# A change to a kernel

A Trainium2 kernel in raw Bass. Each change is traced through the code before it is run; then its result is given, and at the end why.

## The inputs

From the reference program:

~~~python
D_MODEL = 1024
BATCH = 1
SEQ = 256
DEPTH = 1
DEC_BATCH = 8
DEC_SEQ = 4
PAST_LEN = 256
PAGE_SIZE = 128
HEAD_DIM = 64
N_MIXERS = 4
MIX_W = D_MODEL
GROUP_W = MIX_W // N_MIXERS
H_A = GROUP_W // HEAD_DIM
H_B = GROUP_W // HEAD_DIM
H_C = GROUP_W // HEAD_DIM
H_D = GROUP_W // HEAD_DIM
LORA_W = 64
LORA_A = 64
LORA_G = 128
A_PROJ = 3 * GROUP_W + LORA_W + LORA_A + LORA_G
B_PROJ = 3 * GROUP_W + H_B
C_PROJ = 2 * GROUP_W
D_PROJ = 3 * GROUP_W
IN_W = A_PROJ + B_PROJ + C_PROJ + D_PROJ
IN_SPLITS = (A_PROJ, A_PROJ + B_PROJ, A_PROJ + B_PROJ + C_PROJ)
CHUNK = 128
Q_BLOCK = 128
DIL_PATTERNS = ((128, 1), (512, 4), (2048, 16))
DIL_MAX_WINDOW = 2048
N_MEM = 256
CA_HEADS = 4
CA_HEAD_DIM = D_MODEL // CA_HEADS
CA_W = CA_HEADS * CA_HEAD_DIM
PEER_HEADS = 8
PEER_DK = 256
N_KEYS = 128
N_EXPERTS = N_KEYS * N_KEYS
PEER_TOPK = 16
PEER_BLOCK = 128
FORGET_BIAS = 3.0
NORM_EPS = 1e-6
GN_EPS = 64e-5
NEG_INF = -1e30
kernel_name = "hybrid_rwkv7_fox_sgu_dilated_peer_step"
~~~

The reference program's inputs, by name, type and shape:

~~~text
x_prompt: float32 [1, 256, 1024]
x_sample: float32 [8, 4, 1024]
mem_prompt: float32 [1, 256, 1024]
state_a_wkv: float32 [1, 8, 4, 64, 64]
state_a_shift: float32 [1, 8, 1024]
cache_b_k: float32 [1, 20, 128, 4, 64]
cache_b_v: float32 [1, 20, 128, 4, 64]
cache_b_logf: float32 [1, 20, 128, 4]
cache_d_k: float32 [1, 8, 256, 4, 64]
cache_d_v: float32 [1, 8, 256, 4, 64]
cache_mem_k: float32 [1, 8, 256, 4, 256]
cache_mem_v: float32 [1, 8, 256, 4, 256]
page_table: int32 [8, 2]
norm_g: float32 [1, 3, 1024]
w_in: float32 [1, 1024, 3076]
b_f: float32 [1, 4]
a_mu: float32 [1, 1024]
a_w0: float32 [1, 256]
a_w2: float32 [1, 64, 256]
a_a0: float32 [1, 256]
a_a2: float32 [1, 64, 256]
a_g2: float32 [1, 128, 256]
a_kk: float32 [1, 256]
a_ka: float32 [1, 256]
a_rk: float32 [1, 4, 64]
a_lnw: float32 [1, 256]
a_lnb: float32 [1, 256]
c_lng: float32 [1, 256]
c_lnb: float32 [1, 256]
c_ws: float32 [1, 4, 128, 128]
c_bs: float32 [1, 4, 128]
out_g: float32 [1, 1024]
w_out: float32 [1, 1024, 1024]
ca_mem_g: float32 [1, 1024]
ca_wq: float32 [1, 1024, 1024]
ca_wk: float32 [1, 1024, 1024]
ca_wv: float32 [1, 1024, 1024]
ca_wo: float32 [1, 1024, 1024]
peer_wq: float32 [1, 1024, 2048]
peer_keys: float32 [1, 8, 2, 128, 128]
peer_u: float32 [1, 16384, 1024]
peer_v: float32 [1, 16384, 1024]
final_g: float32 [1024]
~~~

## The kernel

This version passes the check below. Parts that the changes do not touch are left out, as marked.

~~~python
from contextlib import ExitStack
import concourse.bass as bass
import numpy as np
from concourse import mybir
ALU = mybir.AluOpType
ACT = mybir.ActivationFunctionType
F32 = mybir.dt.float32
I32 = mybir.dt.int32
U32 = mybir.dt.uint32
X = mybir.AxisListType.X
P = 128
D = 1024
KC = D // P
T = 256
B, Q = 8, 4
TS = B * Q
N = T + TS
TILES = [(0, P), (P, P), (T, TS)]
HD = 64
PAST = 256
PAGE = 128
# ... lines 22 to 28 left out
BLOCKS = (
# ... lines 30 to 34 left out
    + [("w_out", 256 * i, 256, "T") for i in range(4)]
    + [("ca_wq", 256 * i, 256, "F") for i in range(4)]
    + [("ca_wo", 256 * i, 256, "T") for i in range(4)]
    + [("peer_wq", 256 * i, 256, "F") for i in range(8)]
# ... lines 39 to 44 stand in the diff
WCOLS = 260
BQ, BK, CU, DQ, DK = 8, 10, 12, 14, 16
# ... lines 47 to 49 left out
    for b, (name, c0, n, form) in enumerate(BLOCKS):
# ... lines 51 to 56 left out
UNITS, LAST = linear_units()
ADDS = ("w_out", "ca_wo")
# ... lines 59 to 99 left out
        mult = sum(((off >= 0) & (off <= w) & (off % d == 0)) * 1.0 for w, d in DIL)
# ... lines 101 to 112 left out
    where, at = {}, 0
# ... lines 114 to 125 left out
class Steps:
# ... lines 127 to 129 left out
    def sem(self, name):
        if name not in self.sems:
            self.sems[name] = self.new(name)
            self.order.setdefault(name, [])
        return self.sems[name]
    def inc(self, name, step=None):
        s = self.sem(name)
        self.order[name].append(step)
        return s, 1
    def at(self, name, step):
        s = self.sem(name)
        order = self.known.get(name)
        return s, 1 if order is None else order.index(step) + 1
    def now(self, name):
        return self.sem(name), len(self.order[name])
def sbuf_map(nc):
    m = {}
    at = [(nc.sbuf_base + 63) // 64 * 64]
    places = {}
    def put(name, *shape, dt=F32, rows=P):
        size = int(np.prod(shape)) * 4
        places[name] = at[0]
        m[name] = nc.alloc_sbuf_tensor_at(name, [rows, *shape], dt, offset=at[0])
        at[0] += (size + 63) // 64 * 64
        return m[name]
    put("const", CONST.shape[1])
    put("cols", NCOLS)
    put("xT", KC, N)
    put("W", RING, KC, WCOLS)
    put("YT", KC, N)
# ... lines 160 to 165 stand in the diff
    put("xm", 2, D)
    norms_end = at[0]
    at[0] = base
    put("hT", 18, N)
    put("hTok", 3, TW)
    at[0] = max(at[0], norms_end)
# ... lines 172 to 203 left out
    end, at[0] = at[0], mix
# ... lines 205 to 212 left out
    put("sg", 2, P)
    put("QB", 2, B, 2, 32)
    put("SS", 2, PAST + TS)
# ... lines 216 to 224 stand in the diff
    at[0] = mix2
    assert at[0] <= nc.sbuf_usable_end, at[0]
    at[0] = max(at[0], end)
    at[0] = base
# ... lines 229 to 232 left out
    peer = at[0]
# ... lines 234 to 243 left out
    at[0] = peer
# ... lines 245 to 267 left out
    at[0] = places["YT"]
    put("qPa", KC, N)
    at[0] = places["const"] + 4 * CONST_AT["m_ab"][0]
# ... lines 271 to 273 left out
def build(nc, io, steps_known=None):
    ctx = ExitStack()
    with ctx:
        S = Steps(lambda n: ctx.enter_context(nc.semaphore(n)), steps_known)
        M = sbuf_map(nc)
        PS = ctx.enter_context(nc.psum_tensor("ps", [P, 8, 512], F32))
# ... lines 280 to 282 left out
def program(nc, io, S, M, PS, block):
    inc, at, now = S.inc, S.at, S.now
    def cst(name, rows=P, cols=None):
        a, n = CONST_AT[name]
        return M["const"][0:rows, a:a + (cols or n)]
# ... lines 288 to 293 left out
    xT, W, YT, stat, stage = M["xT"], M["W"], M["YT"], M["stat"], M["stage"]
    hT, hTok = M["hT"], M["hTok"]
    ident = cst("ident")
    lw, aa, gg, kk, kp, bh, kh, t1, KR = (M[k] for k in ("lw", "aa", "gg", "kk", "kp", "bh", "kh", "t1", "KR"))
    dlt, lora = M["dlt"], M["lora"]
    Gc, Pp, Pi, t2 = (dlt[:, 2 * j:2 * j + 2, :] for j in range(4))
    TOK, WA, U0, U0n, YLT, Y0 = (M[k] for k in ("TOK", "WA", "U0", "U0n", "YLT", "Y0"))
# ... lines 301 to 310 stand in the diff
        + [s for h in range(1, 7) for s in (("lin", 33 + h), ("score", h))] + [("score", 7), ("peer", 0)])
    X1, XN, gr, hX, QX, MK, MV, MR, SCx, PTx, SSx, PTy, softx = (
        M[k] for k in ("X1", "XN", "gr", "hX", "QX", "MK", "MV", "MR", "SCx", "PTx", "SSx", "PTy", "softx"))
# ... lines 314 to 317 left out
    def x_of_block(b):
        return "xT" if b < 12 or 24 <= b < 28 or b >= 32 else "xmT" if b < 20 else "YT"
    def peer_tiles():
        return ((0, 0, 8), (1, 8, 8), (2, 16, 2))
    AUNITS = [(BQ, BK, TBV, 2, h, qb) for h in range(4) for qb in range(2)] \
        + [(DQ, DK, TDV, 6, h, qb) for h in range(4) for qb in range(2)]
    NA = len(AUNITS)
    SC, PT, LFU, lf, soft = (M[k] for k in ("SC", "PT", "LFU", "lf", "soft"))
    KTB, VB, KTD, VD, VL, QB, SS, PTs = (M[k] for k in ("KTB", "VB", "KTD", "VD", "VL", "QB", "SS", "PTs"))
# ... lines 327 to 342 left out
        return M[name][0:m].rearrange("p a b -> p (a b)")[:, 0:4 * m].rearrange("p (a b) -> p a b", a=4)
    XB, XV, XU = (M[k][0:TS].rearrange("p a b -> p (a b)").rearrange("p (b f) -> p b f", b=B)
# ... lines 345 to 350 stand in the diff
    @block.sync
    def _(sp):
        sp.dma_start(M["x"][:, 0, :], io["x_all"][0:P, :]).then_inc(S.sem("x0_in"), 16)
        sp.dma_start(M["cols"][:], io["cols"]).then_inc(S.sem("cols_in"), 16)
        sp.dma_start(M["const"][:], io["const"]).then_inc(S.sem("const_in"), 16)
        sp.dma_start(M["x"][:, 1, :], io["x_all"][P:T, :]).then_inc(S.sem("x1_in"), 16)
# ... lines 357 to 362 stand in the diff
                sp.wait_ge(S.sem("pe_lin"), LAST[b - RING])
            sp.dma_start(W[:, b % RING, :, 0:n], io[name].rearrange("(k p) n -> p k n", p=P)[:, :, c0:c0 + n])\
                .then_inc(S.sem(f"w{b % RING}_in"), 16)
# ... lines 366 to 370 left out
        sp.dma_start(M["shift"][:], io["shift"]).then_inc(S.sem("rwp_in"), 16)
        sp.dma_start(S0T[:], io["s0T"]).then_inc(S.sem("rwp_in"), 16)
        for a, n, name in ((0, GW, "c_lng"), (GW, GW, "c_lnb"), (2 * GW, 4, "b_f")):
            sp.dma_start(M["rows"][:, a:a + n], io[name].to_broadcast([P, n])).then_inc(S.sem("rows_in"), 16)
        for b in range(3, 20):
            load_block(b)
        sp.wait_ge(*at("act_lin", ("unit", LAST[11])))
        n_out = 0
        for name, src in (("o_bk", hT[:, BK:BK + 2, :]), ("o_dk", hT[:, DK:DK + 2, :]),
                          ("o_tok0", hTok[:, 0, :]), ("o_tok1", hTok[:, 1, :]), ("o_tok2", hTok[0:TS, 2, :])):
            sp.dma_start(io[name], src).then_inc(S.sem("out_sp"), 16)
# ... lines 382 to 388 left out
        sp.wait_ge(*at("dve_y", "a"))
# ... lines 390 to 396 stand in the diff
        sp.dma_start(io["o_lf"], lf[:]).then_inc(S.sem("out_sp"), 16)
        sp.wait_ge(*at("dve_sg", ("v", 2)))
        sp.dma_start(io["o_cv"], VL[0:TS, 2, :]).then_inc(S.sem("out_sp"), 16)
        for b in range(20, 23):
            load_block(b)
# ... lines 402 to 404 left out
        for t, (t0, m) in enumerate(TILES):
            sp.dma_start(X1[0:m, t, :], io["x_all"][t0:t0 + m, :]).then_inc(S.sem("X1_in"), 16)
        for r in range(3):
            sp.dma_start(gr[:, r, :], io["gains"][r:r + 1, :].to_broadcast([P, D])).then_inc(S.sem("gr_in"), 16)
# ... lines 409 to 412 left out
        for i in range(2 * B):
# ... lines 414 to 416 left out
            sp.dma_start(MR[:, i % 4, :], io["mk_s" if i < B else "mv_s"][i % B]).then_inc(S.sem(f"mr{i % 4}_in"), 16)
# ... lines 418 to 426 left out
        for t, (t0, m) in enumerate(TILES):
            sp.wait_ge(*at("dve_fin", ("y", t)))
            sp.dma_start(io["o_y"][t0:t0 + m, :], X1[0:m, t, :]).then_inc(S.sem("out_sp"), 16)
        sp.wait_ge(S.sem("out_sp"), 16 * (n_out + 8))
# ... lines 431 to 437 stand in the diff
                    pe.wait_ge(*at("dve_xT", npose[0] - 6))
                for j in range(4):
                    k = 4 * half + j
                    ins = tr(xpose_bank(npose[0])[:, j * P:j * P + m], src[0:m, k * P:(k + 1) * P], ident[0:m, 0:m])
                ins.then_inc(*inc(done, npose[0]))
                npose[0] += 1
        pe.wait_ge(S.sem("const_in"), 16)
# ... lines 445 to 472 stand in the diff
            ins.then_inc(*inc("pe_rw", "lora_w"))
# ... lines 474 to 480 left out
        def headsum(src, bank, step):
            for c in range(2):
# ... lines 483 to 492 stand in the diff
        def rw_tile(t):
            t0, m = TILES[t]
# ... lines 495 to 500 stand in the diff
                pe.wait_ge(*at("act_rw", ("y0", t - 1)))
            for j, src in enumerate((KR[:, :, 0, :], bh, kh, vT)):
# ... lines 503 to 505 left out
            ins.then_inc(*inc("pe_rw", ("tok", t)))
# ... lines 507 to 511 left out
            for i, par, c, h, ph in heads():
                ins = mm(PS[0:m, 2 + par, c * 2 * m:(c + 1) * 2 * m], bh[ph, c, t0:t0 + m],
                         KR[ph, c, 0:2, t0:t0 + m], start=True, stop=True)
            ins.then_inc(*inc("pe_rw", ("x1", t)))
            for i, par, c, h, ph in heads():
# ... lines 517 to 522 stand in the diff
                         bh[ph, c, t0:t0 + m], start=True, stop=True)
            ins.then_inc(*inc("pe_rw", ("x3", t)))
            def four(bank, lhs, rhs, step):
                for i in range(4):
# ... lines 527 to 532 stand in the diff
                pe.wait_ge(*at("act_rw", ("P2", t)))
# ... lines 534 to 560 stand in the diff
                mm(PS[0:m, 6, hs(h)], R(i), TOK[0:m, 0, hs(h)], start=True, stop=True)
# ... lines 562 to 567 stand in the diff
            ins.then_inc(*inc("pe_rw", ("u0", t)))
# ... lines 569 to 580 left out
            for cc in range(4):
# ... lines 582 to 590 left out
                ins.then_inc(*inc("pe_rw", ("mn", t, cc)))
        def rw_scan():
            pe.wait_ge(*at("dve_rw", ("mn", 1)))
# ... lines 594 to 599 stand in the diff
                             start=True, stop=True)
                ins.then_inc(*inc("pe_rw", ("st", n)))
        def rw_sample():
            hs = lambda h: slice(h * HD, (h + 1) * HD)
            pe.wait_ge(*at("dve_rw", ("T", 2)))
# ... lines 605 to 624 left out
        def rw_out():
# ... lines 626 to 641 left out
        def attn():
            for s in range(NA + 2):
                if s < NA:
                    u = s
                    qc, kc, _, _, h, qb = AUNITS[u]
# ... lines 647 to 661 left out
                    ins.then_inc(*inc("pe_at", ("sc", u)))
# ... lines 663 to 668 stand in the diff
                    ins.then_inc(*inc("pe_at", ("pt", u)))
                if s >= 2:
                    u = s - 2
                    _, _, vc, _, h, qb = AUNITS[u]
                    pe.wait_ge(*at("act_at", ("pt", u)))
# ... lines 674 to 678 left out
                                 start=kt == 0, stop=kt == qb, skip_group_check=True)
# ... lines 680 to 685 stand in the diff
                if t == 2:
# ... lines 687 to 692 left out
        def sattn():
            for g, (kc, vc) in enumerate(((BK, TBV), (DK, TDV))):
                ps = PS[:, 2 + g, :]
                if g == 0:
                    pe.wait_ge(*at("dve_sg", ("y", 2)))
                    pe.wait_ge(*at("pool_sa", "q"))
                    pe.wait_ge(*at("dve_sa", "lfn"))
                    pe.wait_ge(S.sem("gath_in"), 16 * 16)
# ... lines 701 to 715 left out
            for g in range(2):
                pe.wait_ge(*at("dve_sa", ("p", g)))
                for kt in range(2):
                    tr(PS[:, 4 + g, kt * P:(kt + 1) * P], SS[:, g, kt * P:(kt + 1) * P], ident)
                tr(PS[0:TS, 4 + g, 2 * P:3 * P], SS[:, g, PAST:], ident).then_inc(*inc("pe_sa", ("pt", g)))
            for g, vc in enumerate((TBV, TDV)):
                pe.wait_ge(*at("act_sa", ("pt", g)))
                pe.wait_ge(S.sem("gv_in" if g == 0 else "dv_in"), 16 * 16 if g == 0 else 16)
# ... lines 724 to 733 left out
        def gnorm():
            for g in range(4):
                pe.wait_ge(*at("act_gn", ("sq", g)))
                if g == 0:
                    pe.wait_ge(*at("act_sa", ("pt", 1)))
# ... lines 739 to 741 left out
        def norm(i):
# ... lines 743 to 753 left out
        def cross(_):
            nu = len(CUNITS)
            for s in range(nu + 2):
                if s < nu:
                    h, qb = CUNITS[s]
                    if s == 0:
                        pe.wait_ge(*at("act_lin", ("unit", LAST[27])))
# ... lines 761 to 768 left out
                if 1 <= s <= nu:
                    u = s - 1
                    pe.wait_ge(*at("dve_cx", ("p", u)))
                    if u >= 2:
                        pe.wait_ge(*at("act_cx", ("pt", u - 2)))
                    for kt in range(2):
                        ins = tr(PS[:, 4 + u % 2, kt * P:(kt + 1) * P], SCx[:, u % 2, kt * P:(kt + 1) * P], ident)
                    ins.then_inc(*inc("pe_cx", ("pt", u)))
                if s >= 2:
                    u = s - 2
                    h, qb = CUNITS[u]
                    pe.wait_ge(*at("act_cx", ("pt", u)))
# ... lines 781 to 790 left out
        def scross(_):
            pe.wait_ge(*at("pool_cx", "q"))
            for b in range(B):
                rows = slice(32 * (b // 2), 32 * (b // 2) + 32)
                pe.wait_ge(S.sem(f"mr{b % 4}_in"), 16 * (b // 4 + 1))
# ... lines 796 to 805 left out
            for b in range(B):
                pe.wait_ge(S.sem(f"mr{b % 4}_in"), 16 * ((b + B) // 4 + 1))
# ... lines 808 to 821 left out
        def score(h):
# ... lines 823 to 826 left out
            pe.wait_ge(*at("act_lin", ("unit", LAST[32 + h])))
# ... lines 828 to 835 left out
        def peer(_):
            pe.wait_ge(S.sem("act_s"), NIT)
            residual([2])
            def rounds(t, it, j):
                for k in range(TOPK):
                    pe.wait_ge(S.sem(f"v{k % NR}_in"), (it * (TOPK // NR) + k // NR + 1) * 16)
# ... lines 842 to 855 left out
            for half in range(2):
# ... lines 857 to 874 stand in the diff
                attn()
            elif stage_name == "sgu":
                sgu()
            elif stage_name == "sattn":
# ... lines 879 to 887 left out
            elif stage_name == "rw_tile":
# ... lines 889 to 896 left out
    def _(act):
        A = nc.scalar.activation
        act.wait_ge(S.sem("const_in"), 16)
        for i, (kind, t) in enumerate(NORMS0):
            m = rows_of(kind, t)
            act.wait_ge(S.sem(f"{kind}{t}_in"), 16)
# ... lines 903 to 906 left out
        for i, (kind, t) in enumerate(NORMS0):
            m = rows_of(kind, t)
# ... lines 909 to 920 stand in the diff
                if name == "w_in" and t is None:
                    j = c0 // P if c0 < 1536 else (c0 - 1796) // P + CU if c0 < 2052 else (c0 - 2308) // P + DQ
                    dst = hT[:, j, :]
                    scale = HD ** -0.5 if j in (BQ, BQ + 1, DQ, DQ + 1) else 1.0
                elif name == "ca_wq":
                    dst, scale = hX[:, c0 // P, :], 256 ** -0.5
                elif name == "peer_wq":
                    dst = qP(c0 // P)
                elif name == "w_in":
                    m = TILES[t][1]
                    off = {1536: TBV, 2052: TCV, 2820: TDV}[c0]
                    dst, src = hTok[0:m, t, off:off + nn], PS[0:m, u % 2, 0:nn]
                else:
                    k = u - LAST[11]
                    dst, src = stage[:, k % 2, :], PS[:, u % 2, 0:256]
                    if k >= 2:
                        act.wait_ge(S.sem(f"out_stage{k % 2}"), 16 * (k // 2))
                ins = A(dst, src, ACT.Copy, scale=scale)
                ins.then_inc(*inc("act_lin", ("unit", u + 1)))
                if 12 <= b < 20:
                    act.wait_ge(*at("act_lin", ("unit", u + 1)))
# ... lines 942 to 950 stand in the diff
                    ins = A(dst[:, c, :], PS[:, bank + c, 0:N], ACT.Sigmoid, bias=col(name, c))
                ins.then_inc(*inc("act_rw", step))
# ... lines 953 to 970 stand in the diff
            A(TOK[0:m, 0, :], PS[0:m, 6, 0:GW], ACT.Copy)
# ... lines 972 to 988 stand in the diff
            act.wait_ge(*at("pe_rw", ("y0", t)))
# ... lines 990 to 995 stand in the diff
            act.wait_ge(*at("pe_rw", "var"))
            A(t2, PS[:, 2:4, 0:N], ACT.Sqrt, scale=1.0 / HD, bias=cst("eps")[:, 1:2]).then_inc(*inc("act_rw", "yrs"))
        def log_forget():
            act.wait_ge(*at("dve_lf", "x"))
            for step, src, dst, kw in (("abs", 0, 12, {}), ("exp", 12, 12, {"scale": -1.0}), ("ln", 12, 12, {"bias": 1.0})):
                f = {"abs": ACT.Abs, "exp": ACT.Exp, "ln": ACT.Ln}[step]
                A(soft[:, dst:dst + 12], soft[:, src:src + 12], f, **kw).then_inc(*inc("act_lf", step))
                act.wait_ge(*now("act_lf"))
        def attn():
            for s in range(NA + 1):
# ... lines 1006 to 1010 left out
                if s >= 1:
                    u = s - 1
                    w = P * (AUNITS[u][5] + 1)
                    act.wait_ge(*at("pe_at", ("pt", u)))
                    if u >= 2:
# ... lines 1016 to 1021 stand in the diff
                A(VL[0:m, t, :], hTok[0:m, t, TCV:TCV + GW], ACT.Gelu, accum_out=soft[0:m, 32 + t:33 + t])\
# ... lines 1023 to 1028 stand in the diff
        def sattn():
            for g in range(2):
                act.wait_ge(*at("dve_sa", ("sc", g)))
                A(SS[:, g, :], SS[:, g, :], ACT.Exp, bias=soft[:, 48 + g:49 + g], accum_out=soft[:, 50 + g:51 + g])\
                    .then_inc(*inc("act_sa", ("p", g)))
            for g in range(2):
                act.wait_ge(*at("pe_sa", ("pt", g)))
                A(PTs[:, g, 0:2, :].rearrange("p a b -> p (a b)"), PS[:, 4 + g, 0:2 * P], ACT.Copy)
                A(PTs[0:TS, g, 2, :], PS[0:TS, 4 + g, 2 * P:3 * P], ACT.Copy).then_inc(*inc("act_sa", ("pt", g)))
        def gnorm():
# ... lines 1039 to 1046 left out
        def norm(i):
# ... lines 1048 to 1060 left out
        def cross(_):
            nu = len(CUNITS)
            for s in range(nu + 1):
                if s < nu:
                    act.wait_ge(*at("dve_cx", ("mx", s)))
                    if s >= 2:
                        act.wait_ge(*at("pe_cx", ("pt", s - 2)))
                    A(SCx[:, s % 2, :], PS[:, 2 + s % 2, 0:MEM], ACT.Exp, bias=softx[:, 8 + s % 2:9 + s % 2],
                      accum_out=softx[:, 10 + s % 2:11 + s % 2]).then_inc(*inc("act_cx", ("p", s)))
                if s >= 1:
                    u = s - 1
                    act.wait_ge(*at("pe_cx", ("pt", u)))
                    if u >= 2:
                        act.wait_ge(*at("pe_cx", ("o", u - 2)))
                    A(PTx[:, u % 2, :, :].rearrange("p a b -> p (a b)"), PS[:, 4 + u % 2, 0:2 * P], ACT.Copy)\
                        .then_inc(*inc("act_cx", ("pt", u)))
        def scross(_):
# ... lines 1078 to 1085 left out
        def score(h):
# ... lines 1087 to 1091 left out
        def peer(_):
# ... lines 1093 to 1102 left out
            def finish(t):
                src = PS[:, 2 + 2 * t:4 + 2 * t, :] if t < 2 else PS[0:TS, 0:2, :]
# ... lines 1105 to 1111 left out
                act.wait_ge(*now("act_fin"))
                A(M["gs"][0:m, 8 + t:9 + t], M["gs"][0:m, 4 + t:5 + t], ACT.Sqrt, scale=1.0 / D, bias=cst("eps", m, 1))\
                    .then_inc(*inc("act_fin", ("rms", t)))
            for t, it0, n in peer_tiles():
# ... lines 1116 to 1119 left out
                else:
                    for j in range(n):
# ... lines 1122 to 1128 stand in the diff
            elif stage_name in EXTRA:
                EXTRA[stage_name](arg)
            elif stage_name == "lf":
# ... lines 1132 to 1138 left out
            elif stage_name == "gnorm":
                gnorm()
            elif stage_name == "rw_pre":
                rw_pre()
            elif stage_name == "rw_kk":
# ... lines 1144 to 1149 stand in the diff
        for j in range(2):
            act.wait_ge(S.sem(f"out_stage{j}"), 16 * ((nst + 1 - j) // 2))
    @block.vector
    def _(dve):
        V = nc.vector
# ... lines 1155 to 1159 left out
        def feature_major(n, src_xn, kind, t, dst, gain, done):
            m = rows_of(kind, t)
            t0 = TILES[t][0]
# ... lines 1163 to 1167 left out
        for i, (kind, t) in enumerate(NORMS0):
# ... lines 1169 to 1175 left out
            if i >= 1:
                kd, tt = NORMS0[i - 1]
                feature_major(2 * i - 2, None, kd, tt, M["xT"] if kd == "x" else M["xmT"], "g0" if kd == "x" else "gm", "dve_xT")
        feature_major(8, None, "xm", 1, M["xmT"], "gm", "dve_xT")
        def link(ins, sem="dve_seq", step=None):
            ins.then_inc(*inc(sem, step))
# ... lines 1182 to 1187 stand in the diff
            dve.wait_ge(S.sem("rwp_in"), 16 * 5)
            V.tensor_copy(M["shiftc"][:, :, 0:1], pa[:, :, T - 1:T])
            link(V.tensor_copy(M["shiftc"][:, :, 1:], pa[:, :, T + Q - 1::Q]), "dve_rw", "shiftc")
# ... lines 1191 to 1198 left out
        def rw_kk():
# ... lines 1200 to 1202 left out
            TT(t2, kk[:], kk[:], ALU.mult).then_inc(*inc("dve_rw", "kksq"))
# ... lines 1204 to 1223 left out
            ins.then_inc(*inc("dve_rw", "bon"))
        def rw_vec():
# ... lines 1226 to 1230 left out
            TT(KR[:, :, 1, :], Pp, rT, ALU.mult).then_inc(*inc("dve_rw", "kh"))
            dve.wait_ge(*at("pe_rw", "bonus"))
            link(TT(aa[:], PS[:, 4:6, 0:N], vT, ALU.mult), "dve_rw", "bonus")
        def rw_tile(t):
            t0, m = TILES[t]
# ... lines 1236 to 1253 left out
            for par in range(2):
                src = PS[0:m, 6 + par, 0:2 * m].rearrange("p (c s) -> p c s", c=2)
# ... lines 1256 to 1280 left out
            for cc in range(4):
                bank = (2, 3, 6, 7)[cc]
                n = 4 * t + cc
                dve.wait_ge(*at("pe_rw", ("mn", t, cc)))
# ... lines 1285 to 1291 left out
        def rw_scan():
            for n in range(8):
                dve.wait_ge(*at("pe_rw", ("st", n)))
                for c in range(2):
                    last = n * CH + CH - 1
                    ins = STT(ST[:, n + 1, c, :], PS[:, 2 + n % 2, c * HD:(c + 1) * HD], Pp[:, c, last:last + 1],
                              NPr[:, n, c, :], ALU.mult, ALU.add)
                link(ins, "dve_st", n)
        def rw_sample():
# ... lines 1301 to 1314 left out
        def rw_out():
# ... lines 1316 to 1336 left out
        def log_forget():
            dve.wait_ge(*at("act_lin", ("unit", LAST[6])))
# ... lines 1339 to 1345 left out
            STT(lf[:].rearrange("p t h -> p (t h)"), soft[:, 0:12], 0.0, soft[:, 12:24], ALU.min, ALU.subtract)\
                .then_inc(*inc("dve_lf", "lf"))
            dve.wait_ge(*now("dve_lf"))
        def attn():
            for s in range(NA + 2):
                if s < NA:
                    qc, _, _, _, h, qb = AUNITS[s]
# ... lines 1353 to 1366 left out
                    if s >= 2:
                        dve.wait_ge(*at("pe_at", ("pt", s - 2)))
# ... lines 1369 to 1378 left out
                if s >= 2:
                    u = s - 2
                    _, _, _, yc, h, qb = AUNITS[u]
# ... lines 1382 to 1385 left out
        def sgu():
# ... lines 1387 to 1403 left out
            for t, (t0, m) in enumerate(TILES):
# ... lines 1405 to 1408 left out
                else:
                    for c in range(2):
                        ins = TT(M["sg"][:, c, 0:m].rearrange("p (b q) -> p b q", q=Q),
                                 mix[:, c, :].rearrange("p (b q) -> p b q", q=Q),
                                 M["bsr"][:, c, 0:Q].unsqueeze(1).to_broadcast([P, B, Q]), ALU.add)
                    link(ins)
# ... lines 1415 to 1422 stand in the diff
                V.tensor_copy(M["LFP"][:, pg, :].rearrange("p (b h t) -> p b h t", b=B, h=4),
                              lfg[:, :, pg, :].unsqueeze(3).to_broadcast([P, B, 4, Q]))
# ... lines 1425 to 1432 left out
                link(V.tensor_reduce(soft[:, 48 + g:49 + g], SS[:, g, :], X, ALU.max, negate=True), "dve_sa", ("sc", g))
            for g in range(2):
                dve.wait_ge(*at("act_sa", ("p", g)))
                link(V.reciprocal(soft[:, 52 + g:53 + g], soft[:, 50 + g:51 + g]))
                V.tensor_scalar(SS[:, g, :], SS[:, g, :], soft[:, 52 + g:53 + g], None, ALU.mult)\
                    .then_inc(*inc("dve_sa", ("p", g)))
# ... lines 1439 to 1447 left out
        def gnorm():
# ... lines 1449 to 1455 left out
        def linear_add(b):
# ... lines 1457 to 1460 left out
            for u in range(LAST[b - 1], LAST[b]):
                _, cc, nn, t = UNITS[u]
                m, c0 = TILES[t][1], BLOCKS[b][1]
                dve.wait_ge(*at("pe_lin", ("unit", u + 1)))
                x = X1[0:m, t, c0:c0 + nn]
                TT(x, x, PS[0:m, u % 2, 0:nn], ALU.add).then_inc(S.sem("dve_lin"), 1)
        def norm(i):
# ... lines 1468 to 1474 left out
        def cross(_):
# ... lines 1476 to 1494 left out
        def scross(_):
# ... lines 1496 to 1500 left out
        def peer(_):
# ... lines 1502 to 1546 left out
            def body(it, par, x, last=False):
# ... lines 1548 to 1556 left out
                for k in range(TOPK):
                    dve.wait_ge(S.sem(f"u{k % NR}_in"), (it * (TOPK // NR) + k // NR + 1) * 16)
# ... lines 1559 to 1571 left out
            def finish(t):
                m = TILES[t][1]
                dve.wait_ge(*at("act_fin", ("rms", t)))
                src = PS[:, 2 + 2 * t:4 + 2 * t, :] if t < 2 else PS[0:TS, 0:2, :]
# ... lines 1576 to 1579 left out
                dve.wait_ge(*now("dve_fin"))
            dve.wait_ge(*now("dve_seq"))
# ... lines 1582 to 1596 left out
        EXTRA = {"norm": norm, "cross": cross, "scross": scross, "peer": peer, "lin": linear_add}
        for stage_name, arg in ORDER:
# ... lines 1599 to 1616 left out
            elif stage_name == "rw_tile":
# ... lines 1618 to 1620 left out
            elif stage_name == "rw_sample":
                rw_sample()
            elif stage_name == "rw_out":
                rw_out()
# ... lines 1625 to 1630 stand in the diff
        G.memset(ST[:, 0, :, :], 0.0).then_inc(*inc("pool_rw", "zero"))
        for c in range(2):
# ... lines 1633 to 1635 left out
            for dst, src in ((XB, TOK[0:TS, 1, c * P:(c + 1) * P]), (XV, TOK[0:TS, 3, c * P:(c + 1) * P]),
                             (XU, U0[0:TS, c * P:(c + 1) * P])):
                ins = G.tensor_tensor(dst, src.unsqueeze(1).to_broadcast([TS, B, P]),
# ... lines 1639 to 1646 stand in the diff
                for par in range(2):
                    a = par * 16 + h * Q
# ... lines 1649 to 1664 stand in the diff
        pool.wait_ge(*at("act_lin", ("unit", LAST[27])))
        for c in range(KC):
# ... lines 1667 to 1672 left out
        def gather(name, it, k, par):
            ring, idx = (UR, M["idxu"]) if name == "u" else (VR, M["idxv"])
# ... lines 1675 to 1677 left out
            G.indirect_dma_start(ring[:, k % NR, :], None, io[f"peer_{name}"],
                                 bass.IndirectOffsetOnAxis(ap=idx[:, par, k:k + 1], axis=0))\
                .then_inc(S.sem(f"{name}{k % NR}_in"), 16)
# ... lines 1681 to 1702 left out
def kernel(**inputs):
# ... lines 1704 to 1706 left out
    ins, outs = {}, {}
# ... lines 1708 to 1715 left out
        ins[k] = f[k][0]
# ... lines 1717 to 1750 left out
        io = {}
# ... lines 1752 to 1757 left out
    for _ in range(2):
# ... lines 1759 to 1763 left out
    tok = np.concatenate([r[f"o_tok{t}"] for t in range(3)])
    bv, dv = tok[:, TBV:TBV + GW].reshape(N, 4, HD), tok[:, TDV:TDV + GW].reshape(N, 4, HD)
    lf = r["o_lf"].transpose(1, 0, 2).reshape(3 * P, 4)
# ... lines 1767 to 1777 left out
~~~

## The check

Each version is built for the chip and then run in the instruction-level simulator with its race detector on. The run must end, and the outputs must be finite and agree with the reference within bounds. A version can fail by a data race, a semaphore race, a deadlock, NaN or inf, wrong values, a read of memory that it has not written, or a refusal by the build. The simulator fills memory that was never written with NaN and refuses most reads of bytes that still belong to an earlier tile.

## Change 1, to the kernel above

~~~diff
--- before.py
+++ after.py
@@ -39,6 +39,7 @@
 )
 RING = 3
 NR = 8
+GAP = 3
 AHEAD = 4
 NIT = 18
 LINKS = 15
@@ -160,6 +161,9 @@
     put("stat", 32)
     put("stage", 2, 256)
     put("rows", 776)
+    put("lfg", B * 2, 4)
+    put("pt", B * 2, dt=I32)
+    put("idx", B * 2, dt=U32)
     base = at[0]
     put("x", 3, D)
     put("xn", 2, D)
@@ -216,9 +220,6 @@
     put("PTs", 2, 3, P)
     put("LFP", 2, P)
     put("LFN", P, rows=TS)
-    put("lfg", B * 2, 4)
-    put("pt", B * 2, dt=I32)
-    put("idx", B * 2, dt=U32)
     mix2, at[0] = at[0], mix
     put("SQ", KC, N)
     put("RS", 4, N)
@@ -301,10 +302,9 @@
     MT, NPr, ST, S0T = M["MT"], M["NP"], M["ST"], M["S0T"]
     rT, kT, vT = hT[:, 0:2, :], hT[:, 2:4, :], hT[:, 4:6, :]
     ORDER = (
-        [("lin", b) for b in range(12)] + [("rw_pre", 0), ("lin", 12), ("rw_kk", 0), ("lin", 13), ("lin", 14),
-         ("rw_vec", 0), ("rw_tile", 0), ("rw_tile", 1), ("rw_scan", 0), ("rw_tile", 2), ("rw_sample", 0), ("rw_out", 0)]
-        + [("lf", 0), ("lin", 15), ("lin", 16), ("lin", 17), ("attn", 0), ("sgu", 0), ("lin", 18), ("lin", 19),
-           ("sattn", 0), ("gnorm", 0)]
+        [("lin", b) for b in range(4)] + [("rw_pre", 0), ("rw_kk", 0), ("rw_vec", 0), ("rw_tile", 0), ("rw_tile", 1),
+         ("rw_scan", 0), ("rw_tile", 2), ("rw_sample", 0), ("rw_out", 0), ("fill", 11), ("lf", 0), ("attn", 0),
+         ("sgu", 0), ("sattn", 0), ("fill", 19), ("gnorm", 0)]
         + [("lin", b) for b in range(20, 24)] + [("norm", 0)] + [("lin", b) for b in range(24, 28)]
         + [("cross", 0), ("scross", 0)] + [("lin", b) for b in range(28, 32)] + [("norm", 1)]
         + [("lin", 32), ("score", 0), ("lin", 33)]
@@ -345,6 +345,7 @@
                   for k in ("AB", "AK", "A1"))
     def xpose_bank(j):
         return PS[:, 2 + j % 6, :]
+    paced = {}
     NORMS0 = [("x", t) for t in range(3)] + [("xm", t) for t in range(2)]
     def rows_of(kind, t):
         return TILES[t][1] if kind == "x" else P
@@ -357,6 +358,7 @@
         sp.dma_start(M["x"][0:TS, 2, :], io["x_all"][T:N, :]).then_inc(S.sem("x2_in"), 16)
         for t in range(2):
             sp.dma_start(M["xm"][:, t, :], io["mem_prompt"][t * P:(t + 1) * P, :]).then_inc(S.sem(f"xm{t}_in"), 16)
+        sp.dma_start(M["pt"][:], io["page_table"].to_broadcast([P, B * 2])).then_inc(S.sem("pt_in"), 16)
         def load_block(b):
             name, c0, n, _ = BLOCKS[b]
             if b >= RING:
@@ -390,7 +392,6 @@
         sp.dma_start(M["wm"][:], io["wsT"]).then_inc(S.sem("sgu_in"), 16)
         sp.dma_start(M["wm4"][:], io["ws4"]).then_inc(S.sem("sgu_in"), 16)
         sp.dma_start(M["bsr"][:], io["bsr"]).then_inc(S.sem("sgu_in"), 16)
-        sp.dma_start(M["pt"][:], io["page_table"].to_broadcast([P, B * 2])).then_inc(S.sem("pt_in"), 16)
         sp.dma_start(KTD[:], io["dkT"]).then_inc(S.sem("dk_in"), 16)
         sp.dma_start(VD[:], io["dv"]).then_inc(S.sem("dv_in"), 16)
         sp.wait_ge(*at("dve_lf", "lf"))
@@ -431,7 +432,7 @@
     @block.tensor
     def _(pe):
         mm, tr = nc.tensor.matmul, nc.tensor.transpose
-        npose = [0]
+        npose, filled = [0], [KC * LAST[3]]
         def transposes(kind, t, src, m, done):
             for half in range(2):
                 if npose[0] >= 6:
@@ -445,28 +446,41 @@
         for i, (kind, t) in enumerate(NORMS0):
             pe.wait_ge(*at("dve_xn", (kind, t)))
             transposes(kind, t, M["xn"][:, i % 2, :], rows_of(kind, t), "pe_xT")
-        def linear(b, src="xT"):
-            name, c0, n, form = BLOCKS[b]
-            pe.wait_ge(S.sem(f"w{b % RING}_in"), 16 * (b // RING + 1))
-            w = W[:, b % RING, :, :]
-            for u in range(LAST[b - 1] if b else 0, LAST[b]):
-                _, cc, nn, t = UNITS[u]
+        def product(u, k):
+            b, cc, nn, t = UNITS[u]
+            src = x_of_block(b)
+            if k == 0:
+                if u == LAST[b - 1] or u == 0:
+                    pe.wait_ge(S.sem(f"w{b % RING}_in"), 16 * (b // RING + 1))
+                if u == LAST[11]:
+                    pe.wait_ge(*at("dve_xT", 9))
                 if u >= 2:
                     dve, count = EVAC[u - 2]
                     pe.wait_ge(S.sem("dve_lin" if dve else "act_lin"), count)
-                a = M[src]
+            a, w = M[src], W[:, b % RING, k, :]
+            if t is None:
+                ins = mm(PS[:, u % 2, 0:a.shape[2]], w[:, cc:cc + nn], a[:, k, :], start=k == 0, stop=k == KC - 1)
+            else:
+                t0, m = TILES[t]
+                ins = mm(PS[0:m, u % 2, 0:nn], a[:, k, t0:t0 + m], w[:, 0:nn], start=k == 0, stop=k == KC - 1)
+            if k == KC - 1:
+                ins.then_inc(*inc("pe_lin", ("unit", u + 1)))
+        def linear(b):
+            for u in range(LAST[b - 1] if b else 0, LAST[b]):
                 for k in range(KC):
-                    if t is None:
-                        ins = mm(PS[:, u % 2, 0:a.shape[2]], w[:, k, cc:cc + nn], a[:, k, :],
-                                 start=k == 0, stop=k == KC - 1)
-                    else:
-                        t0, m = TILES[t]
-                        ins = mm(PS[0:m, u % 2, 0:nn], a[:, k, t0:t0 + m], w[:, k, 0:nn],
-                                 start=k == 0, stop=k == KC - 1)
-                ins.then_inc(*inc("pe_lin", ("unit", u + 1)))
+                    product(u, k)
+        def gap(label, n=GAP):
+            for _ in range(min(n, KC * LAST[19] - filled[0])):
+                product(*divmod(filled[0], KC))
+                filled[0] += 1
+            paced[label] = filled[0] // KC
+        def fill(b):
+            gap(("fill", b), max(0, KC * LAST[b] - filled[0]))
         def rw_pre():
             pe.wait_ge(S.sem("rwp_in"), 16 * 5)
             pe.wait_ge(*at("dve_xT", 9))
+            gap("xs", 16)
+            gap("tanh", 12)
             pe.wait_ge(*at("act_rw", "tanh"))
             for c in range(2):
                 ins = mm(PS[:, 2 + c, 0:N], lora[0:64, c * P:(c + 1) * P], t1[0:64, 0, :], start=True, stop=True)
@@ -483,10 +497,12 @@
                 ins = mm(PS[:, bank + c, 0:N], cst("headsum"), src[:, c, :], start=True, stop=True)
             ins.then_inc(*inc("pe_rw", step))
         def rw_kk():
+            gap("kksq", 12)
             pe.wait_ge(*at("dve_rw", "kksq"))
             pe.wait_ge(*at("act_rw", "sigw"))
             headsum(t2, 2, "kkn")
         def rw_vec():
+            gap("bon", 24)
             pe.wait_ge(*at("dve_rw", "bon"))
             pe.wait_ge(*at("act_rw", "siga"))
             headsum(t2, 4, "bonus")
@@ -495,6 +511,7 @@
             a1t, a3t, a2t, a4t, a16, off = tile_mats(t)
             if t == 0:
                 pe.wait_ge(*at("act_rw", "g"))
+                gap("kh", 8)
                 pe.wait_ge(*at("dve_rw", "kh"))
             else:
                 pe.wait_ge(*at("dve_rw", ("mn", t - 1)))
@@ -517,6 +534,7 @@
                 ins = mm(PS[0:m, 4 + par, c * 2 * m:(c + 1) * 2 * m], kh[ph, c, t0:t0 + m],
                          KR[ph, c, 0:2, t0:t0 + m], start=True, stop=True)
             ins.then_inc(*inc("pe_rw", ("x2", t)))
+            gap(("tok", t))
             pe.wait_ge(*at("act_rw", ("tok", t)))
             for i, par, c, h, ph in heads():
                 ins = mm(PS[0:m, 6 + par, c * m:(c + 1) * m], KR[ph, c, 0, t0:t0 + m],
@@ -527,6 +545,7 @@
                     ins = mm(PS[0:m, bank, i * m:(i + 1) * m], lhs(i), rhs(i), start=True, stop=True)
                 ins.then_inc(*inc("pe_rw", (step, t)))
             R, PA, PTA, PB, PTB = ((lambda i, q=quad(k, m): q[:, i, :]) for k in ("R", "PA", "PTA", "PB", "PTB"))
+            gap(("R0", t))
             pe.wait_ge(*at("dve_rw", ("R0", t)))
             four(2, a1t, a16, "P2")
             if t == 2:
@@ -534,27 +553,33 @@
                 four(4, PA, R, "R1")
             else:
                 four(3, a16, a1t, "P2T")
+                gap(("P2T", t))
                 pe.wait_ge(*at("act_rw", ("P2", t)))
                 four(4, PA, R, "R1")
                 pe.wait_ge(*at("act_rw", ("P2T", t)))
                 four(5, PTA, PA, "P4")
                 four(2, PA, PTA, "P4T")
+                gap(("P4T", t))
                 pe.wait_ge(*at("act_rw", ("P4", t)))
                 pe.wait_ge(*at("dve_rw", ("R1", t)))
                 four(3, PB, R, "R2")
                 pe.wait_ge(*at("act_rw", ("P4T", t)))
                 four(4, PTB, PB, "P8")
+                gap(("P8", t))
                 pe.wait_ge(*at("act_rw", ("P8", t)))
                 pe.wait_ge(*at("dve_rw", ("R2", t)))
                 four(2, PA, R, "R3")
+                gap(("R3", t))
                 pe.wait_ge(*at("dve_rw", ("R3", t)))
                 for i in range(4):
                     ins = tr(PS[:, 5, i * P:(i + 1) * P], R(i), ident)
                 ins.then_inc(*inc("pe_rw", ("T16", t)))
                 four(4, off, R, "Q")
+                gap(("Q", t))
                 pe.wait_ge(*at("act_rw", ("T16", t)))
                 pe.wait_ge(*at("act_rw", ("Q", t)))
                 four(3, PTA, PB, "Z")
+            gap(("T", t))
             pe.wait_ge(*at("dve_rw", ("T", t)))
             hs = lambda h: slice(h * HD, (h + 1) * HD)
             for i, par, c, h, ph in heads():
@@ -562,6 +587,7 @@
                 ins = mm(PS[0:m, 6, 256 + h * HD:256 + (h + 1) * HD], a2t(i), TOK[0:m, 3, hs(h)],
                          start=True, stop=True)
             ins.then_inc(*inc("pe_rw", ("wa", t)))
+            gap(("wa", t))
             pe.wait_ge(*at("act_rw", ("wa", t)))
             for i, par, c, h, ph in heads():
                 ins = mm(PS[0:m, 7, hs(h)], R(i), WA[0:m, 1, hs(h)], start=True, stop=True)
@@ -594,6 +620,7 @@
             pe.wait_ge(*at("pool_rw", "zero"))
             for n in range(8):
                 if n:
+                    gap(("st", n))
                     pe.wait_ge(*at("dve_st", n - 1))
                 for c in range(2):
                     ins = mm(PS[:, 2 + n % 2, c * HD:(c + 1) * HD], MT[:, n, c, :], ST[:, n, c, :],
@@ -663,6 +690,7 @@
                 if 1 <= s <= NA:
                     u = s - 1
                     qb = AUNITS[u][5]
+                    gap(("p", u))
                     pe.wait_ge(*at("dve_at", ("p", u)))
                     for kt in range(qb + 1):
                         ins = tr(PS[:, 4 + u % 2, kt * P:(kt + 1) * P], SC[:, u % 2, kt * P:(kt + 1) * P], ident)
@@ -680,6 +708,7 @@
                     ins.then_inc(*inc("pe_at", ("o", u)))
         def sgu():
             for t, (t0, m) in enumerate(TILES):
+                gap(("sg", t), 4)
                 pe.wait_ge(*at("dve_sg", ("v", t)))
                 if t == 0:
                     pe.wait_ge(*at("dve_at", ("o", NA - 1)))
@@ -857,18 +886,16 @@
                 ins = mm(PS[0:TS, half, :], cst("groupsum"), M["VR"][:, 0, half * 512:(half + 1) * 512],
                          start=True, stop=True)
             ins.then_inc(*inc("pe_fin", "sum"))
-        EXTRA = {"norm": norm, "cross": cross, "scross": scross, "score": score, "peer": peer}
+        EXTRA = {"norm": norm, "cross": cross, "scross": scross, "score": score, "peer": peer, "fill": fill}
         pe.wait_ge(*at("dve_xT", 5))
         for stage_name, arg in ORDER:
             if stage_name == "lin":
-                if arg == 12:
-                    pe.wait_ge(*at("dve_xT", 9))
                 if arg == 20:
                     pe.wait_ge(*at("dve_gn", 3))
                 elif arg == 28:
                     pe.wait_ge(*at("act_cx", "ys"))
                     pe.wait_ge(*at("dve_cx", ("o", len(CUNITS) - 1)))
-                linear(arg, x_of_block(arg))
+                linear(arg)
             elif stage_name in EXTRA:
                 EXTRA[stage_name](arg)
             elif stage_name == "attn":
@@ -909,12 +936,20 @@
             act.wait_ge(*at("act_sq", i))
             A(stat[0:m, 8 + i:9 + i], stat[0:m, i:i + 1], ACT.Sqrt, scale=1.0 / D,
               bias=cst("eps", m, 1)).then_inc(*inc("act_rms", i))
+        taken = [LAST[3]]
+        def catch_up(label):
+            while taken[0] < paced[label]:
+                evacuate_units(taken[0], taken[0] + 1)
+                taken[0] += 1
+        def fill(b):
+            catch_up(("fill", b))
         def evacuate(b):
-            name = BLOCKS[b][0]
-            if name in ADDS:
-                return
-            for u in range(LAST[b - 1] if b else 0, LAST[b]):
-                _, cc, nn, t = UNITS[u]
+            if BLOCKS[b][0] not in ADDS:
+                evacuate_units(LAST[b - 1] if b else 0, LAST[b])
+        def evacuate_units(first, end):
+            for u in range(first, end):
+                b, cc, nn, t = UNITS[u]
+                name = BLOCKS[b][0]
                 c0 = BLOCKS[b][1] + cc
                 act.wait_ge(*at("pe_lin", ("unit", u + 1)))
                 src, scale = PS[:, u % 2, 0:N], 1.0
@@ -942,9 +977,11 @@
                     out = io["o_memk"][c0:c0 + P, :] if t is None else io["o_memv"][t * P:(t + 1) * P, c0:c0 + 256]
                     act.dma_start(out, stage[:, k % 2, :]).then_inc(S.sem(f"out_stage{k % 2}"), 16)
         def rw_pre():
+            catch_up("xs")
             act.wait_ge(*at("dve_rw", "xs"))
             A(t1[0:64, 0, :], hT[0:64, 6, :], ACT.Tanh).then_inc(*inc("act_rw", "tanh"))
             A(t1[:, 1, :], hT[:, 7, :], ACT.Sigmoid).then_inc(*inc("act_rw", "sigg"))
+            catch_up("tanh")
             for step, name, bank, dst in (("sigw", "w0", 2, lw), ("siga", "a0", 4, aa)):
                 act.wait_ge(*at("pe_rw", "lora_w" if bank == 2 else "lora_a"))
                 for c in range(2):
@@ -953,18 +990,22 @@
             act.wait_ge(*at("pe_rw", "lora_g"))
             A(gg[:], PS[:, 6:8, 0:N], ACT.Copy).then_inc(*inc("act_rw", "g"))
         def rw_kk():
+            catch_up("kksq")
             act.wait_ge(*at("dve_rw", "kkm"))
             A(t2, t2, ACT.Sqrt).then_inc(*inc("act_rw", "kkr"))
             act.wait_ge(*at("dve_rw", "Gx"))
             A(Pi, Gc, ACT.Exp, scale=-1.0).then_inc(*inc("act_rw", "Pi"))
             A(t1[:], t1[:], ACT.Exp).then_inc(*inc("act_rw", "Pex"))
             A(Pp, Gc, ACT.Exp).then_inc(*inc("act_rw", "P"))
+            catch_up("bon")
         def rw_tile(t):
             m = TILES[t][1]
             def take(dst, bank, step):
                 act.wait_ge(*at("pe_rw", (step, t)))
                 A(quad(dst, m), PS[0:m, bank, 0:4 * m].rearrange("p (a b) -> p a b", a=4), ACT.Copy)\
                     .then_inc(*inc("act_rw", (step, t)))
+            if t == 0:
+                catch_up("kh")
             act.wait_ge(*at("pe_rw", ("tok", t)))
             if t:
                 act.wait_ge(*at("pe_rw", ("mn", t - 1, 3)))
@@ -972,17 +1013,25 @@
             A(TOK[0:m, 1, :], PS[0:m, 6, GW:], ACT.Copy, scale=-1.0)
             A(TOK[0:m, 2:4, :], PS[0:m, 7, :].rearrange("p (a b) -> p a b", a=2), ACT.Copy)\
                 .then_inc(*inc("act_rw", ("tok", t)))
+            catch_up(("R0", t))
             take("PA", 2, "P2")
             if t < 2:
                 take("PTA", 3, "P2T")
+                catch_up(("P2T", t))
                 take("PB", 5, "P4")
                 take("PTB", 2, "P4T")
+                catch_up(("P4T", t))
                 take("PA", 4, "P8")
+                catch_up(("P8", t))
                 act.wait_ge(*at("pe_rw", ("R3", t)))
+                catch_up(("R3", t))
                 take("PTA", 5, "T16")
                 take("PB", 4, "Q")
+                catch_up(("Q", t))
+            catch_up(("T", t))
             act.wait_ge(*at("pe_rw", ("wa", t)))
             A(WA[0:m], PS[0:m, 6, :].rearrange("p (a b) -> p a b", a=2), ACT.Copy).then_inc(*inc("act_rw", ("wa", t)))
+            catch_up(("wa", t))
             act.wait_ge(*at("pe_rw", ("u0", t)))
             A(U0[0:m], PS[0:m, 7, 0:GW], ACT.Copy)
             A(U0n[0:m], PS[0:m, 7, 0:GW], ACT.Copy, scale=-1.0).then_inc(*inc("act_rw", ("u0n", t)))
@@ -990,6 +1039,9 @@
             t0 = TILES[t][0]
             A(Y0[:, :, t0:t0 + m], PS[:, 4, 0:2 * m].rearrange("p (a b) -> p a b", a=2), ACT.Copy)\
                 .then_inc(*inc("act_rw", ("y0", t)))
+        def rw_scan():
+            for n in range(1, 8):
+                catch_up(("st", n))
         def rw_out():
             act.wait_ge(*at("dve_rw", "yc"))
             A(t1[:], Y0[:], ACT.Square).then_inc(*inc("act_rw", "ysq"))
@@ -1016,6 +1068,7 @@
                         act.wait_ge(*at("pe_at", ("o", u - 2)))
                     A(PT[:, u % 2, :, :].rearrange("p a b -> p (a b)")[:, 0:w], PS[:, 4 + u % 2, 0:w], ACT.Copy)\
                         .then_inc(*inc("act_at", ("pt", u)))
+                    catch_up(("p", u))
         def sgu():
             act.wait_ge(*at("dve_y", "a"))
             for t, (t0, m) in enumerate(TILES):
@@ -1023,6 +1076,7 @@
                     .then_inc(*inc("act_sg", ("v", t)))
             A(hT[:, CU:CU + 2, :], hT[:, CU:CU + 2, :], ACT.Gelu).then_inc(*inc("act_sg", "u"))
             for t, (t0, m) in enumerate(TILES):
+                catch_up(("sg", t))
                 act.wait_ge(*at("dve_sg", ("var", t)))
                 A(soft[0:m, 44 + t:45 + t], soft[0:m, 38 + t:39 + t], ACT.Sqrt, scale=1.0 / GW,
                   bias=cst("eps", m, 1)).then_inc(*inc("act_sg", ("rms", t)))
@@ -1122,7 +1176,7 @@
                         finish(j)
                         weights(it0 + j, j)
             finish(2)
-        EXTRA = {"norm": norm, "cross": cross, "scross": scross, "score": score, "peer": peer}
+        EXTRA = {"norm": norm, "cross": cross, "scross": scross, "score": score, "peer": peer, "fill": fill}
         for stage_name, arg in ORDER:
             if stage_name == "lin":
                 evacuate(arg)
@@ -1144,6 +1198,8 @@
                 rw_kk()
             elif stage_name == "rw_tile":
                 rw_tile(arg)
+            elif stage_name == "rw_scan":
+                rw_scan()
             elif stage_name == "rw_out":
                 rw_out()
         nst = LAST[19] - LAST[11]
@@ -1182,6 +1238,9 @@
             dve.wait_ge(*now(sem))
         TT = V.tensor_tensor
         STT = V.scalar_tensor_tensor
+        dve.wait_ge(S.sem("pt_in"), 16)
+        dve.wait_ge(S.sem("const_in"), 16)
+        link(V.tensor_scalar(M["idx"][:], M["pt"][:], float(PAGE), cst("prow"), ALU.mult, ALU.add), "dve_sa", "idx")
         def rw_pre():
             pa = hT[:, 0:8, :]
             dve.wait_ge(*at("act_lin", ("unit", LAST[3])))
@@ -1415,8 +1474,6 @@
                 link(TT(YT[:, 4:6, t0:t0 + m], M["sg"][:, :, 0:m], hT[:, CU:CU + 2, t0:t0 + m], ALU.mult),
                      "dve_sg", ("y", t))
         def sattn():
-            dve.wait_ge(S.sem("pt_in"), 16)
-            link(V.tensor_scalar(M["idx"][:], M["pt"][:], float(PAGE), cst("prow"), ALU.mult, ALU.add), "dve_sa", "idx")
             dve.wait_ge(S.sem("glf_in"), 16 * 16)
             lfg = M["lfg"][:].rearrange("p (b g) h -> p b g h", g=2)
             for pg in range(2):
@@ -1625,6 +1682,10 @@
     @block.gpsimd
     def _(pool):
         G = nc.gpsimd
+        pool.wait_ge(*at("dve_sa", "idx"))
+        for i in range(B * 2):
+            G.indirect_dma_start(M["lfg"][:, i, :], None, io["lf_pool"],
+                                 bass.IndirectOffsetOnAxis(ap=M["idx"][:, i:i + 1], axis=0)).then_inc(S.sem("glf_in"), 16)
         pool.wait_ge(*at("dve_xn", ("xm", 1)))
         pool.wait_ge(*at("act_lin", ("unit", 1)))
         G.memset(MT[:], 0.0)
@@ -1639,8 +1700,16 @@
                                       cst("batch", TS).unsqueeze(2).to_broadcast([TS, B, P]), ALU.mult)
             ins.then_inc(*inc("pool_rw", ("x", c)))
         pool.wait_ge(*at("dve_y", "a"))
+        for name, dst, pool_rows in (("gath_in", KTB[:], "k_pool"), ("gv_in", VB[:], "v_pool")):
+            for i in range(B * 2):
+                b, pg = divmod(i, 2)
+                d = dst[:, b, pg, :, :].rearrange("p a b -> p (a b)") if name == "gath_in" else dst[:, b, pg, :]
+                G.indirect_dma_start(d, None, io[pool_rows], bass.IndirectOffsetOnAxis(ap=M["idx"][:, i:i + 1], axis=0))\
+                    .then_inc(S.sem(name), 16)
         G.memset(QB[:], 0.0).then_inc(*inc("pool_sa", "z"))
         pool.wait_ge(*now("pool_sa"))
+        for name in ("gath_in", "gv_in"):
+            pool.wait_ge(S.sem(name), 16 * 16)
         for g, qc in enumerate((BQ, DQ)):
             for h in range(4):
                 ph = slice(HD * (h % 2), HD * (h % 2) + HD)
@@ -1649,16 +1718,6 @@
                     ins = G.tensor_copy(QB[ph, g, par::2, h // 2, a:a + Q],
                                         hT[ph, qc + h // 2, T:N].rearrange("p (b q) -> p b q", q=Q)[:, par::2, :])
         ins.then_inc(*inc("pool_sa", "q"))
-        pool.wait_ge(*now("pool_sa"))
-        pool.wait_ge(*at("dve_sa", "idx"))
-        for name, dst, pool_rows, width in (("glf_in", M["lfg"][:], "lf_pool", 4), ("gath_in", KTB[:], "k_pool", 256),
-                                            ("gv_in", VB[:], "v_pool", 256)):
-            for i in range(B * 2):
-                b, pg = divmod(i, 2)
-                d = dst[:, i, :] if width == 4 else \
-                    (dst[:, b, pg, :, :].rearrange("p a b -> p (a b)") if name == "gath_in" else dst[:, b, pg, :])
-                G.indirect_dma_start(d, None, io[pool_rows], bass.IndirectOffsetOnAxis(ap=M["idx"][:, i:i + 1], axis=0))\
-                    .then_inc(S.sem(name), 16)
         pool.wait_ge(*at("dve_gn", 3))
         G.memset(QX[:], 0.0).then_inc(*inc("pool_cx", "z"))
         pool.wait_ge(*now("pool_cx"))
~~~

### Trace

1. Hunks in order.
- `GAP = 3`. SBUF: `lfg`, `pt`, `idx` move ahead of `base` and leave the mix region.
- ORDER: only blocks 0 to 3 run up front; blocks 4 to 19 become products in gaps, with `("fill", 11)` before `lf` and `("fill", 19)` after `sattn`.
- `paced` dictionary. Sync: the `pt` load moves to the start.
- Tensor: `linear` is split into `product(u, k)`; `gap` and `fill` are new; gaps enter rw_pre, rw_kk, rw_vec, rw_tile, rw_scan, attn, sgu. Banks 0 and 1.
- Tensor dispatch: the `dve_xT` 9 wait moves into `product`.
- Scalar: `evacuate_units`, `catch_up`, calls at matching labels, a scalar `rw_scan`.
- Vector: `idx` is computed at the start. Gpsimd: lf gathers first; k and v gathers after `dve_y` "a".

2. Space and the moved tiles. `lfg` is 16*4*4 = 256 bytes, `pt` and `idx` 64 each: 384 bytes of permanent growth, taken out of the mix region. They lie below `base`, and no phase buffer overlays them. `pt` is written by the sync DMA (`pt_in`), and the vector engine waits 16 before reading it. `const_in` covers `prow`. `idx` is linked on `dve_sa`, which gpsimd waits for before gathering. The index path is ordered.

3. k and v gathers. They write KTB and VB after `pool.wait_ge(*at("dve_y", "a"))`, the same step behind which sync already loads KTD and VD. The lines fixing KTB's overlay are left out, so the gate itself cannot be fully checked. The `gath_in` and `gv_in` totals are still 16*16.

4. `paced` is filled while the tensor block is traced, and the scalar block comes later in the program, so each label exists when read.

5. Unit count. w_in has blocks at 0, 256, 512, 768, 1024, 1280, 1796, 2308, 2564 in F form (two units each) and 1536, 2052, 2820 in T form (three tiles each). Blocks 0 to 3 give LAST[3] = 8. Blocks 4 to 11 give 5*2 + 3*3 = 19, so LAST[11] = 27. Blocks 12 to 19 are memory blocks 256 wide: F gives two units, and T over two memory tiles also gives two. Hence LAST[16] = 37 and LAST[19] = 43, in whichever order the k and v blocks stand.

6. First trips, tensor against scalar. `filled` starts at 64. "xs" takes 16: units 8 and 9, `filled` 80, paced 10. "tanh" takes 12: unit 10 and half of 11, `filled` 92, paced 11. Starting unit 11 needs unit 9 evacuated; scalar does that in `catch_up("xs")`, before its tanh. "kksq" brings 104, paced 13; unit 12 needs unit 10, taken in `catch_up("tanh")`. "bon" takes 24, units 13 to 15. Unit 15 needs unit 13, which scalar evacuates at `catch_up("bon")`, after waiting for "Gx". Does Gx depend on "bonus"? Vector prints its "bonus" wait only after "kh", and scalar's Pp for "kh" comes after Gx, so Gx precedes it. No cycle shows here.

7. Middle trips. "kh" brings 136. A full rw_tile has nine gaps (tok, R0, P2T, P4T, P8, R3, Q, T, wa), 27 products: 163 after tile 0, 190 after tile 1. rw_scan has n = 1 to 7, 21 products: 211. Tile 2 has tok, R0, T, wa, 12 products: 223. `fill(11)` wants 8*27 = 216, already passed, so it adds max(0, -7) = 0. All of blocks 4 to 11 are done by then, and `log_forget`, which waits for LAST[6], has its data.

8. attn: the gap at ("p", u) runs for u = 0 to 15, adding 48: 271. sgu: three gaps of 4, adding 12: 283. sattn has no gap. So before `fill(19)` the tensor queue has issued 283 products, which is 283 // 8 = 35 complete units; `pe_lin` can reach at most 35.

9. Ring loads on sync. `sp.wait_ge(S.sem("pe_lin"), LAST[b - RING])` sits inside `for b in range(3, 20): load_block(b)`. Block 18 needs LAST[15] = 35, which is met when unit 35 ends at product 280, inside sgu. Block 19 needs LAST[16] = 37, that is 296 products. Only 283 exist before `fill(19)`, so 13 are missing. Sync stops at block 19's wait.

10. What stands behind it on sync? In program order: the wait for `act_lin` LAST[11], the output DMAs, `dve_y` "a", then `wm`, `wm4`, `bsr` (`sgu_in`), `KTD` (`dk_in`) and `VD` (`dv_in`). None is issued while sync waits. The diff moved only `pt` ahead of the loop.

11. Does the tensor queue need one of these before `fill(19)`? In `sattn` it prints `pe.wait_ge(S.sem("gv_in" if g == 0 else "dv_in"), 16 * 16 if g == 0 else 16)`. For g = 1 this requires `dv_in` at 16. `sattn` precedes `("fill", 19)` in ORDER. The tensor queue therefore waits for a DMA behind sync's `pe_lin` ≥ 37, and sync waits for products behind that tensor wait. The waits on `sgu_in` and `dk_in` are in left-out lines; wherever they stand before the fill, they would close the same cycle sooner.

12. The earlier ORDER ran lin 15 to 17 before attn, so `pe_lin` passed 37 and sync got through. The removed entries carried that progress. No other instruction increments `pe_lin`.

13. Other places, briefly. Banks 0 and 1 keep the two-unit evacuation wait through EVAC. Block 12's read of xmT follows `dve_xT` 9 at u = LAST[11] = 27. These close.

14. Weighing. The cycle between sync at block 19 and tensor at `dv_in` follows from fixed counts, so it occurs on every schedule. The gather overlay into KTB remains unseen but is gated as KTD is. Nothing printed fails earlier. The forecast is a deadlock, no later than sattn.

Verdict before the run: it deadlocks (chance of passing: 4 in 100).

### Result

The version deadlocked.

~~~text
DeadlockException: Deadlock detected!
simulate(): machine quiescent with 13 timeline(s) still parked — deadlock:
  Core 0: DVE waits for SP, SP waits for PE, PE waits for DVE.
  The program has branches, so an instruction said to be still to come may never run.
  Core 0: DVE is stuck at I-4602 (TensorTensor, kernel.py:1448): sgu_in (Sem119) is 0 and must be >= 48. SP I-230 (DMACopy, kernel.py:392) would add 16, but comes 10 instructions after I-214, where SP is stuck; 2 more instructions would add to it.
  Core 0: SP is stuck at I-214 (DMACopy, kernel.py:366): pe_lin (Sem113) is 34 and must be >= 35. PE I-1390 (Matmult, kernel.py:462) would add 1, but comes 13 instructions after I-1376, where PE is stuck; 56 more instructions 
~~~

## Trying a fix

Steps 9 to 11 found it; `sgu_in` closes the cycle sooner. SP waits for block 18 at `pe_lin` 34 of 35; DVE has `sgu_in` 0 of 48; PE stops after 275 products. The message is cut. Blocks 18 and 19 must load behind `sgu_in`, `dv_in` and the outputs.

~~~diff
--- before.py
+++ after.py
@@ -375,5 +375,5 @@
         for a, n, name in ((0, GW, "c_lng"), (GW, GW, "c_lnb"), (2 * GW, 4, "b_f")):
             sp.dma_start(M["rows"][:, a:a + n], io[name].to_broadcast([P, n])).then_inc(S.sem("rows_in"), 16)
-        for b in range(3, 20):
+        for b in range(3, 18):
             load_block(b)
         sp.wait_ge(*at("act_lin", ("unit", LAST[11])))
@@ -399,5 +399,5 @@
         sp.wait_ge(*at("dve_sg", ("v", 2)))
         sp.dma_start(io["o_cv"], VL[0:TS, 2, :]).then_inc(S.sem("out_sp"), 16)
-        for b in range(20, 23):
+        for b in range(18, 23):
             load_block(b)
         sp.wait_ge(*at("dve_gn", 3))
~~~

Block 17 needs 33 units, reached in attention. The `sgu_in`, `dk_in` and `dv_in` loads then depend on no later product. Block 18 needs 35 units, given by 283 products; block 19 needs 37, given inside `fill(19)`, before its own products. Ring order stays. The remaining risk is a hidden race: the early k and v gathers, or `xmT` read after `sattn`, against overlays in left-out lines. A pass is likelier than not. Chance of passing: 72 in 100.

The patched version passed the check.

The run confirms that no ring of waits remains and that the race detector finds nothing in the early gathers or the late `xmT` reads; it was not run on a chip. The patch cures the fault. "Blocks 18 and 19 must load behind `sgu_in`, `dv_in` and the outputs" claims too much: neither needs `o_lf` or `o_cv` first, and block 18 need not follow `KTD` or `VD`, since `pe_lin` reaches 35 inside `sgu`. The 275 products are counted, not reported.

## Why change 1 failed

The deciding rule, from the code: one issuing queue runs in program order, so a DMA cannot pass an earlier wait on that queue. Before the change, blocks 15 to 17 ran ahead of `attn`, so `pe_lin` reached 39 and SP was past every load up to block 19 without `sgu`. A chip would hang too (not run): the Trainium skill lists unsatisfiable semaphore waits as a cause of hangs.

The trace in hindsight. The forecast of a deadlock was right, but by the wrong links of the ring. Steps 9 to 11 decided it: loads held behind `pe_lin` while a consumer needs a later SP DMA.
- Step 9, "Sync stops at block 19's wait": SP stops one load earlier, at block 18.
- Step 9, "which is met when unit 35 ends at product 280, inside sgu": the tensor queue stops inside `sgu` before product 280, likely at 275. Step 8's 283 is right as a count in program order, but the failing run does not get that far.
- Step 11, "The tensor queue therefore waits for a DMA behind sync's `pe_lin` ≥ 37", and step 14, "The cycle between sync at block 19 and tensor at `dv_in`": the tensor queue never reaches `sattn`. SP waits for PE at block 18, PE waits for DVE inside `sgu`, and DVE waits for `sgu_in`, whose loads stand behind SP's wait.

Step 11 left the `sgu_in` wait open because its line is left out; the message settles it. Step 5 rested on left-out `BLOCKS` lines; the message's required count agrees with it. The doubt of steps 3 and 14 about the k and v gathers is settled for the simulator by the patched version, which passed with them in place.

To carry over. When a change spreads work into later stages, check each wait on that work's counter against the DMAs queued behind it on the same issuing engine: none of them may be needed by a stage before the count is reached.
